# A change to a kernel

A Trainium2 kernel in raw Bass. Each change is traced through the code before it is run; then its result is given, and at the end why.

## The inputs

From the reference program:

~~~python
D_MODEL = 1024
BATCH = 1
SEQ = 512
DEPTH = 1
D_CONV = D_MODEL
CONV_WIDTH = 3
HEAD_DIM = 64
N_HEADS = D_MODEL // HEAD_DIM
N_KV_HEADS = N_HEADS // 8
GROUP = N_HEADS // N_KV_HEADS
WINDOW = 128
BLOCK = 128
N_BUCKETS = 32
MAX_DISTANCE = 128
D_FF = 4 * D_MODEL
EPS = 1e-6
NEG_INF = -1e30
Q_COLS = N_HEADS * HEAD_DIM
KV_COLS = N_KV_HEADS * HEAD_DIM
IN_COLS = 3 * D_CONV + Q_COLS + 2 * KV_COLS + 2 * D_MODEL
SPLITS = (D_CONV, 2 * D_CONV, 3 * D_CONV,
          3 * D_CONV + Q_COLS,
          3 * D_CONV + Q_COLS + KV_COLS,
          3 * D_CONV + Q_COLS + 2 * KV_COLS,
          3 * D_CONV + Q_COLS + 2 * KV_COLS + D_MODEL)
kernel_name = "hybrid_conv_swa_gated_block"
_drawn_inputs = setup_inputs
def setup_inputs(seed: int = 0) -> dict:
    key = jax.random.key(seed)
    ks = jax.random.split(key, 14)
    f32 = jnp.float32
    nrm = lambda k, shape, scale: jax.random.normal(k, shape, f32) * scale
    return {
        "x": nrm(ks[0], (BATCH, SEQ, D_MODEL), 1.0),
        "attn_norm_g": 1.0 + nrm(ks[1], (DEPTH, D_MODEL), 0.05),
        "w_in": nrm(ks[2], (DEPTH, D_MODEL, IN_COLS), D_MODEL ** -0.5),
        "conv_w": nrm(ks[3], (DEPTH, CONV_WIDTH, D_CONV), CONV_WIDTH ** -0.5),
        "w_conv_out": nrm(ks[4], (DEPTH, D_CONV, D_MODEL), D_CONV ** -0.5),
        "attn_sinks": nrm(ks[5], (DEPTH, N_HEADS), 0.5),
        "rel_bias": nrm(ks[6], (N_BUCKETS, N_HEADS), 0.5),
        "w_attn_out": nrm(ks[7], (DEPTH, Q_COLS, D_MODEL), Q_COLS ** -0.5),
        "w_o": nrm(ks[8], (DEPTH, D_MODEL, D_MODEL), D_MODEL ** -0.5),
        "mlp_norm_g": 1.0 + nrm(ks[9], (DEPTH, D_MODEL), 0.05),
        "w_up": nrm(ks[10], (DEPTH, D_MODEL, D_FF), D_MODEL ** -0.5),
        "w_down": nrm(ks[11], (DEPTH, D_FF, D_MODEL), D_FF ** -0.5),
        "final_norm_g": 1.0 + nrm(ks[12], (D_MODEL,), 0.05),
    }
def setup_inputs(seed=0):
    import zlib
    import numpy as np
    out = dict(_drawn_inputs(seed))
    spreads = {}
    factors = {'attn_sinks': 8.0}
    for name, (base, spread) in spreads.items():
        noise = np.random.default_rng([zlib.crc32(name.encode()), seed]).standard_normal(out[name].shape)
        drawn = base * np.exp(spread * noise) if base else spread * noise
        out[name] = __import__('jax').numpy.asarray(drawn.astype(out[name].dtype))
    for name, factor in factors.items():
        out[name] = (out[name] * factor).astype(out[name].dtype)
    return out
~~~

## The kernel

This version passes the check below. Parts that the changes do not touch are left out, as marked.

~~~python
from contextlib import ExitStack
import numpy as np
import concourse.bass as bass
from concourse import mybir
F32 = mybir.dt.float32
F32R = mybir.dt.float32r
ALU = mybir.AluOpType
ACT = mybir.ActivationFunctionType
P = 128
D = 1024
T = 512
KT = D // P
TB = T // P
HEADS, KV, HD = 16, 2, 64
# ... lines 15 to 17 left out
EPS, NEG = 1e-6, -1e30
SCALE = HD ** -0.5
# ... lines 20 to 22 left out
COL_GA = COL_GC + D
SC = 256
S_KV, S_Q = 0, 1
S_MIX = S_Q + 4
# ... lines 27 to 33 stand in the diff
    ratio = np.log(np.maximum(n, exact).astype(np.float32) / exact) / np.log(MAX_DIST / exact)
    large = np.minimum(exact + (ratio * (BUCKETS - exact)).astype(np.int32), BUCKETS - 1)
    return np.where(n < exact, n, large)
# ... lines 37 to 42 left out
def raw_slot(c):
# ... lines 44 to 47 left out
    if c < 2 * S_OUT:
        return (c - 2 * S_MIX) % 3
    return (0, 1, 3, 2)[(c - 2 * S_OUT) % 4]
def raw_uses(c):
# ... lines 52 to 66 stand in the diff
    def __init__(self, reg, first, end):
        self.reg, self.first, self.end = reg, first, end
def at(f, x, step, it):
    if isinstance(it, int):
        return f(x + step * it)
    v = [f(x + step * i) for i in range(it.first, it.end)]
    slope = v[1] - v[0]
    assert all(b - a == slope for a, b in zip(v, v[1:]))
    return it.reg * slope + (v[0] - slope * it.first)
def keys_of(n):
    return ((1,), P) if isinstance(n, int) and n == 0 else ((0, 1), 0)
def index(it):
    return it if isinstance(it, int) else it.reg
def first_of(it):
    return it if isinstance(it, int) else it.first
def build(nc, x, attn_norm_g, w_in, conv_w, w_conv_out, attn_sinks, rel_bias, w_attn_out, w_o,
          mlp_norm_g, w_up, w_down, final_norm_g, out):
    ctx = ExitStack()
    with ctx:
        base = -(-nc.sbuf_base // 64) * 64
        top = [base]
        def place(name, shape, dt=F32, offset=None):
            size = 4 * int(np.prod(shape[1:]))
            if offset is None:
# ... lines 91 to 96 stand in the diff
        qa_at = top[0]
# ... lines 98 to 104 stand in the diff
        khi = place("khi", [P, KV, T], F32R)
        vnat = place("vnat", [P, TB, KV * HD])
        xn = place("xn", [P, TB, D], offset=one_at)
        ysplit = place("ysplit", [P, 2, KT, T], F32R, offset=one_at)
        top[0] = max(top[0], one_at + 4 * 2 * KT * T)
        two_at = top[0]
        klo = place("klo", [P, KV, T], F32R)
        pr = place("pr", [P, 2, 4, 2 * P])
        pt = place("pt", [P, 2, 2, 4 * P], F32R)
        vs = place("vs", [P, 2, KV, 2, HD], F32R)
# ... lines 115 to 135 stand in the diff
        top_m = place("top_m", [P, 2, 4])
        neg_m = place("neg_m", [P, 2, 4])
        snk_d = place("snk_d", [P, 2, 4])
        den = place("den", [P, 2, 4])
        tot = place("tot", [P, 2, 4])
# ... lines 141 to 147 stand in the diff
        x_in = [sem(f"x_in{b}") for b in range(TB)]
        raw_in = [sem(f"raw_in{i}") for i in range(4)]
        rows_in, table_in, bias_out, bias_in, res_in, out_done = (
            sem(n) for n in ("rows_in", "table_in", "bias_out", "bias_in", "res_in", "out_done"))
        hi_ready, lo_ready, row_part = sem("hi_ready"), sem("lo_ready"), sem("row_part")
        half_ready = [sem(f"half_ready{j}") for j in range(2)]
        free_act = [sem(f"free_act{j}") for j in range(2)]
# ... lines 155 to 161 left out
        qk_ready, logits, shift_ready, exp_ready = (sem(n) for n in
                                                    ("qk_ready", "logits", "shift_ready", "exp_ready"))
        tot_ready, rec_ready, p_ready = sem("tot_ready"), sem("rec_ready"), sem("p_ready")
        t_ready, pt_hi, pt_ready, pv_ready, pv_out = (sem(n) for n in
                                                      ("t_ready", "pt_hi", "pt_ready", "pv_ready", "pv_out"))
        low_out = sem("low_out")
        sp_hi, sp_ready = sem("sp_hi"), sem("sp_ready")
# ... lines 169 to 180 stand in the diff
        def wait_apart(eng, s, value):
            wait(eng, s, value)
            if not isinstance(value, int):
                eng.sem_inc(passed, 1)
        def f32(ap):
# ... lines 186 to 191 stand in the diff
            def load_chunk(c, step, it, src):
                its = [it] if isinstance(it, int) else range(it.first, it.end)
                backs = [raw_back(c + step * i) for i in its]
                n = raw_slot(c + step * first_of(it))
                assert all(raw_slot(c + step * i) == n for i in its)
                if backs[0] is not None:
                    wait_apart(sp, lo_ready, at(lambda v: v - min(backs) + 1, c, step, it))
                dst = raw[n][:, :].rearrange("p (k n) -> p k n", k=src.shape[1])
                sp.dma_start(dst, src).then_inc(raw_in[n], 16)
            def load_t(s, step, it, w, col):
                v = w.rearrange("(k p) n -> p k n", p=P)
                for a in range(2):
                    load_chunk(2 * s + a, 2 * step, it, v[:, 4 * a:4 * a + 4, cols(col, SC)])
            def load_row(s, step, it, w, row_tile, col):
                v = w.rearrange("(k p) n -> p k n", p=P)
                for a in range(2):
                    load_chunk(2 * s + a, 2 * step, it, v[:, cols(row_tile + 2 * a, 2), col:col + 512])
# ... lines 209 to 225 left out
            with sp.Fori(0, 4) as n:
                it = Pass(n, 0, 4)
                load_t(S_OUT, 4, it, w_in, n * SC + COL_GC)
                load_t(S_OUT + 1, 4, it, w_conv_out, n * SC)
                load_t(S_OUT + 2, 4, it, w_in, n * SC + COL_GA)
# ... lines 231 to 245 stand in the diff
        @block.gpsimd
        def _(pool):
            g = nc.gpsimd
            g.memset(ident[:, :], 0.0).then_inc(ident_step, 1)
            g.memset(eps[:, :], EPS).then_inc(ident_step, 1)
# ... lines 251 to 268 left out
        def _(pe):
            mm = nc.tensor.matmul
            def transposed_strip(s, step, it, t, tstep, rhs, hooks={}, k_wait=None,
                                 bank_wait=None, by_chunk=False, swapped=False):
                first = first_of(it)
                w = wgt[weight_slot(s + step * first)][:, :, :].rearrange("p c (k n) -> p c k n", k=KT)
                quarters = [(j, e) for j in range(2) for e in range(2)]
                if by_chunk:
                    quarters = [(j, e) for e, j in quarters]
# ... lines 278 to 298 left out
            def row_strip(s, step, it, m, ch, kh, lhs, k_wait=None, hooks={}):
                w = wgt[weight_slot(s + step * first_of(it))][:, :, :].rearrange("p c (k n) -> p c k n", k=4)
                for b in range(TB):
                    acc = bank[4 + b if ch == 0 else b]
                    if kh == 0 and (not isinstance(m, int) or m > 0):
                        wait(pe, row_free, 8 * (m - 1) + (4 * ch + b + 1))
                    for kk in range(4):
                        k = 4 * kh + kk
                        if b == 0 and kk % 2 == 0:
                            wait(pe, lo_ready, at(lambda v: 2 * v + kk // 2 + 1, s, step, it))
                        if b == 0 and k_wait:
                            k_wait(k)
                        lh = lhs[:, 0, k, b * P:(b + 1) * P]
                        ll = lhs[:, 1, k, b * P:(b + 1) * P]
                        mm(acc[:, :], lh, w[:, 0, kk, :], start=(k == 0), stop=False)
                        mm(acc[:, :], ll, w[:, 0, kk, :], start=False, stop=False)
                        last = mm(acc[:, :], lh, w[:, 1, kk, :], start=False, stop=(k == KT - 1))
                        if k == KT - 1:
                            last.then_inc(row_ready, 1)
                        elif kk == 3 and b == TB - 1:
                            last.then_inc(row_part, 1)
                    for f in hooks.get(b, ()):
                        f()
# ... lines 322 to 406 left out
            def branch_group(it, hooks={}):
                transposed_strip(S_OUT, 4, it, 17, 4, h, hooks=hooks)
                transposed_strip(S_OUT + 1, 4, it, 18, 4, ysplit,
                                 k_wait=lambda k: pe.wait_ge(sp_ready, k // 4 + 1) if k % 4 == 0 else None)
                transposed_strip(S_OUT + 2, 4, it, 19, 4, h)
                transposed_strip(S_OUT + 3, 4, it, 20, 4, asplit,
                                 k_wait=lambda k: pe.wait_ge(sp_ready, k // 4 + 3) if k % 4 == 0 else None)
# ... lines 414 to 416 left out
            def residual_transposes(b, ch):
                pe.wait_ge(row_free, 4 * ch + b + 1)
                if ch == 0 and b == 0:
                    pe.wait_ge(row_free, TB)
                if ch == 1 and b == 0:
                    pe.wait_ge(h2_ready, 4)
                for f in range(4):
                    last = nc.tensor.transpose(bank[4 + f][:, b * P:(b + 1) * P],
                                               res[:, b, 512 * ch + f * P:512 * ch + (f + 1) * P], ident[:, :])
                last.then_inc(rt_ready, 1)
            def rt(b, ch):
                return lambda: residual_transposes(b, ch)
            row_strip(S_WO, 0, 0, 0, 0, 0, mix, k_wait=lambda k: pe.wait_ge(mix_ready, k + 1))
# ... lines 430 to 448 stand in the diff
            def slot_free(s, step, it):
# ... lines 450 to 462 stand in the diff
                    c, c1 = 2 * s + e, 2 * s1 + e
                    wait(act, raw_in[raw_slot(c1)], at(lambda v: 16 * raw_uses(v), c, 2 * step, it))
                    if e == 0:
                        slot_free(s - 2, step, it)
                    a(wgt[weight_slot(s1)][:, 0, 1024 * e:1024 * e + 1024], raw[raw_slot(c1)][:, :],
                      ACT.Copy).then_inc(hi_ready, 1)
            act.dma_start(prow[0:KT, :], attn_norm_g.rearrange("a (k p) -> (a k) p", p=P)).then_inc(rows_in, 16)
            act.dma_start(prow[KT:2 * KT, :], mlp_norm_g.rearrange("a (k p) -> (a k) p", p=P)).then_inc(rows_in, 16)
            act.dma_start(prow[2 * KT:5 * KT, :], conv_w.rearrange("a t (k p) -> (a t k) p", p=P)).then_inc(rows_in, 16)
            scratch = tz[:, :, :].rearrange("p a n -> p (a n)")[:, 0:D]
            act.wait_ge(ident_step, 2)
            a(rms[:, 0, 0:1], eps[:, :], ACT.Sqrt)
            for b in range(TB):
                act.wait_ge(x_in[b], 16)
                a(ta[:, :, :].rearrange("p a n -> p (a n)"), xn[:, b, :], ACT.Square,
                  accum_out=ssq[:, b:b + 1]).then_inc(sq_done, 1)
# ... lines 479 to 491 left out
            for kg in range(KV):
                for up in range(2):
                    a(khi[HD * up:HD * up + HD, kg, :], bank[1][HD * kg:HD * kg + HD, :], ACT.Copy,
                      scale=SCALE).then_inc(k_hi, 1)
# ... lines 496 to 600 left out
            def norm_hi(ch):
                act.wait_ge(rt_ready, TB * (ch + 1))
                for f in range(4):
                    k = 4 * ch + f
                    a(h[:, 0, k, :], bank[4 + f][:, :], ACT.Copy, scale=pcol[:, g2 + k:g2 + k + 1]).then_inc(h2_hi, 1)
# ... lines 606 to 660 stand in the diff
            def lo_chunks(s, step=0, it=0, chunks=(0, 1)):
                s1 = s + step * first_of(it)
                for e in chunks:
                    wait(dve, hi_ready, at(lambda w: 2 * w + e + 1, s, step, it))
                    w = wgt[weight_slot(s1)]
                    v.tensor_tensor(w[:, 1, 1024 * e:1024 * e + 1024], raw[raw_slot(2 * s1 + e)][:, :],
                                    f32(w[:, 0, 1024 * e:1024 * e + 1024]), ALU.subtract).then_inc(lo_ready, 1)
# ... lines 668 to 683 left out
            for kg in range(KV):
                src = slice(HD * kg, HD * kg + HD)
# ... lines 686 to 843 left out
            def norm_lo(ch):
                for f in range(4):
                    k = 4 * ch + f
                    dve.wait_ge(h2_hi, k + 1)
                    v.scalar_tensor_tensor(out=h[:, 1, k, :], in0=bank[4 + f][:, :], scalar=pcol[:, g2 + k:g2 + k + 1],
                                           in1=f32(h[:, 0, k, :]), op0=ALU.mult, op1=ALU.subtract).then_inc(h2_ready, 1)
            def add_mixers(ch):
                for b in range(TB):
# ... lines 852 to 912 stand in the diff
    import concourse.bacc as bacc
    from concourse.bass_utils import run_bass_kernel_spmd
# ... lines 915 to 926 left out
~~~

## The check

Each version is built for the chip and then run in the instruction-level simulator with its race detector on. The run must end, and the outputs must be finite and agree with the reference within bounds. A version can fail by a data race, a semaphore race, a deadlock, NaN or inf, wrong values, a read of memory that it has not written, or a refusal by the build. The simulator fills memory that was never written with NaN and refuses most reads of bytes that still belong to an earlier tile.

## Change 1, to the kernel above

~~~diff
--- before.py
+++ after.py
@@ -27,7 +27,14 @@
 S_OUT = S_MIX + 3 * 4
 S_WO = S_OUT + 4 * 4
 S_MLP = S_WO + 4
-STRIPS = S_MLP + 8 * 4
+QUARTERS = 4
+UPS = 4
+PRODUCTS = ("M1", "N2", "M6", "M5", "M7", "M3", "N4")
+M1, N2, M6, M5, M7, M3, N4 = range(7)
+PER_QUARTER = UPS + 7
+SPLITS_AHEAD = 4
+S_SLOT = (0, 1, 2, 3, 0, 1, 2)
+DRAINS = 7
 def t5_bucket(dist):
     n = np.maximum(dist, 0)
     exact = BUCKETS // 2
@@ -52,15 +59,23 @@
     return sum(raw_slot(x) == raw_slot(c) for x in range(c + 1))
 def raw_back(c):
     return next((d for d in range(1, c + 1) if raw_slot(c - d) == raw_slot(c)), None)
-KINDS = (["kv"] + ["q"] * 4 + ["c", "x", "b"] * 4 + ["gc", "co", "ga", "ao"] * 4 + ["up"] * 16)
+KINDS = (["kv"] + ["q"] * 4 + ["c", "x", "b"] * 4 + ["gc", "co", "ga", "ao"] * 4)
 FREES = {"kv": "AD", "q": "AD", "c": "AA", "x": "DD", "b": "DD", "gc": "AA", "co": "DD", "ga": "AA",
-         "ao": "DD", "up": "AA"}
-def row_matrix(s):
-    if S_WO <= s < S_MLP:
-        return 0
-    return (s - S_MLP) // 8 + 1 if s >= S_MLP and (s - S_MLP) % 8 >= 4 else None
+         "ao": "DD"}
 def transposed_before(s):
-    return sum(row_matrix(x) is None for x in range(s))
+    return min(s, S_WO)
+def raw_homes(q):
+    at = {"u0": 0, "u1": 1, "u2": 2, "u3": 3, "B11": 4, "B12": 5, "B22": 6, "B21": 7}
+    for _ in range(q):
+        at = {"u0": at["u3"], "u1": at["B11"], "u2": at["B21"], "u3": at["u1"],
+              "B11": at["u0"], "B12": at["B12"], "B22": at["B22"], "B21": at["u2"]}
+    at["T1"], at["T2"], at["T4"], at["T3"] = at["u0"], at["u1"], at["u2"], at["B12"]
+    return at
+MOVING = ("B11", "B21", "T2", "T1", "T3", "B22", "T4")
+LOADS = ("u0", "u1", "u2", "u3", "B11", "B12", "B22", "B21")
+def loads_into(q, name):
+    home = raw_homes(q)[name]
+    return sum(raw_homes(i)[x] == home for i in range(q + 1) for x in LOADS)
 def frees(engine, half, t):
     return sum(FREES[KINDS[x]][half] == engine for x in range(t + 1))
 class Pass:
@@ -91,6 +106,7 @@
                 offset = top[0]
                 top[0] = -(-(offset + size) // 64) * 64
             return nc.alloc_sbuf_tensor_at(name, shape, dt, offset=offset)
+        ring_at = top[0]
         raw = [place(f"raw{i}", [P, 1024]) for i in range(4)]
         wgt = [place(f"wgt{i}", [P, 2, 2048], F32R) for i in range(3)]
         h = place("h", [P, 2, KT, T], F32R)
@@ -98,7 +114,7 @@
         qa = place("qa", [P, KT, T])
         y = place("y", [P, KT, T])
         mix = place("mix", [P, 2, KT, T], F32R, offset=qa_at)
-        hid = place("hid", [P, 2, KT, T], F32R, offset=qa_at)
+        hid = place("hid", [P, KT, T], offset=qa_at)
         one_at = top[0]
         bias = place("bias", [P, HEADS, 2 * P])
         qs = place("qs", [P, KT, 2, P], F32R)
@@ -115,21 +131,37 @@
         pv_low = place("pv_low", [HD, T])
         asplit = place("asplit", [P, 2, KT, T], F32R, offset=two_at)
         res = place("res", [P, TB, D], offset=two_at)
-        gfin = place("gfin", [P, D], offset=two_at + 4 * TB * D)
+        slot_at = [qa_at + 4 * KT * T, qa_at + 6 * KT * T, two_at + 4 * TB * D, two_at + 4 * TB * D + 2 * KT * T]
+        s_sum_tile = [place(f"s_sum_tile{i}", [P, 4, 2 * P], offset=o + 2 * 4 * 4 * P) for i, o in enumerate(slot_at)]
+        s_hi_tile = [place(f"s_hi_tile{i}", [P, 4, 2 * P], F32R, offset=o) for i, o in enumerate(slot_at)]
+        s_lo_tile = [place(f"s_lo_tile{i}", [P, 4, 2 * P], F32R, offset=o + 2 * 4 * 4 * P) for i, o in enumerate(slot_at)]
         top[0] = max(top[0], two_at + 4 * 2 * KT * T)
         ta = place("ta", [P, 2, T])
+        tz_at = top[0]
         tz = place("tz", [P, 2, T + 2])
+        rbc = place("rbc", [P, TB, P], offset=tz_at + 4 * T)
+        ty_at = top[0]
         ty = place("ty", [P, 2, T])
+        gfin = place("gfin", [P, D], offset=ty_at)
+        BUF = 4 * 2048
+        home_at = [one_at, one_at + 2 * BUF, ring_at + 4 * BUF, ring_at + 6 * BUF,
+                   ring_at, ring_at + BUF, ring_at + 2 * BUF, ring_at + 3 * BUF]
+        high_at = [one_at + BUF, one_at + 3 * BUF, ring_at + 5 * BUF, ring_at + 7 * BUF]
+        home_raw = [place(f"home_raw{i}", [P, 2048], offset=o) for i, o in enumerate(home_at)]
+        home_lo = [place(f"home_lo{i}", [P, 2048], F32R, offset=o) for i, o in enumerate(home_at)]
+        high = [place(f"high{i}", [P, 2048], F32R, offset=o) for i, o in enumerate(high_at)]
         ident = place("ident", [P, P])
-        prow = place("prow", [5 * KT, P])
         pcol = place("pcol", [P, 5 * KT])
         rbt = place("rbt", [HEADS, BUCKETS])
+        rrow_at = top[0]
+        prow = place("prow", [5 * KT, P])
         ext = place("ext", [HEADS, 3 * P])
+        rrow = place("rrow", [P, T], offset=rrow_at)
         sink = place("sink", [P, HEADS])
         eps = place("eps", [P, 1])
         ssq = place("ssq", [P, TB])
         rms = place("rms", [P, 2, TB])
-        ss2 = place("ss2", [P, TB])
+        ss2 = place("ss2", [P, 3, TB])
         rr2 = place("rr2", [P, 2, TB])
         ss3 = place("ss3", [P, 2, TB])
         rms3 = place("rms3", [P, 3, TB])
@@ -141,7 +173,10 @@
         rec = place("rec", [P, 2, 4])
         g1, g2 = 0, KT
         bias_rows = nc.dram_tensor("bias_rows", (HEADS, 3 * P), F32)
-        bank = [ctx.enter_context(nc.psum_tensor(f"bank{i}", [P, T], F32)) for i in range(8)]
+        pair = [ctx.enter_context(nc.psum_tensor(f"pair{i}", [P, 2, T], F32)) for i in range(4)]
+        bank = [pair[i // 2][:, i % 2, :] for i in range(8)]
+        R_CHAIN, R_FIVE, R_TWO = 1, 2, 3
+        REGION = {M1: R_CHAIN, N2: R_TWO, M6: R_CHAIN, M5: R_FIVE, M7: R_CHAIN, M3: R_FIVE, N4: R_CHAIN}
         B_SC, B_PT, B_PV, B_VT = 2, 4, 6, 7
         def sem(name):
             return ctx.enter_context(nc.semaphore(name))
@@ -169,12 +204,18 @@
         mix_f, mix_hi, mix_ready = sem("mix_f"), sem("mix_hi"), sem("mix_ready")
         row_ready, row_free = sem("row_ready"), sem("row_free")
         rt_ready, h2_hi, h2_ready = sem("rt_ready"), sem("h2_hi"), sem("h2_ready")
-        ss2_ready, rr2_step = sem("ss2_ready"), sem("rr2_step")
-        sqr, hid_hi, hid_ready = sem("sqr"), sem("hid_hi"), sem("hid_ready")
+        ss2_ready, rr2_step, rbc_ready = sem("ss2_ready"), sem("rr2_step"), sem("rbc_ready")
+        rrow_t, rrow_ready = sem("rrow_t"), sem("rrow_ready")
+        home_in = [sem(f"home_in{i}") for i in range(8)]
+        m_hi, m_lo, t_sum = sem("m_hi"), sem("m_lo"), sem("t_sum")
+        up_done = [sem(f"up_done{j}") for j in range(2)]
+        relu_done = [sem(f"relu_done{j}") for j in range(2)]
+        squared, s_sum, s_hi, s_lo = sem("squared"), sem("s_sum"), sem("s_hi"), sem("s_lo")
+        prod, drained, gfin_in = sem("prod"), sem("drained"), sem("gfin_in")
         passed = sem("passed")
         root_done, root3_part, root3_done = sem("root_done"), sem("root3_part"), sem("root3_done")
         ss3_ready, gained, fin_step = sem("ss3_ready"), sem("gained"), sem("fin_step")
-        out_left, out_right = sem("out_left"), sem("out_right")
+        out_early, out_late = sem("out_early"), sem("out_late")
         def wait(eng, s, value):
             if not isinstance(value, int) or value > 0:
                 eng.wait_ge(s, value)
@@ -186,6 +227,17 @@
             return ap.bitcast(F32)
         def cols(start, size):
             return bass.ds(start, size)
+        def wait_used(eng, n):
+            if n >= 0:
+                q, i = divmod(n, PER_QUARTER)
+                if i < UPS:
+                    eng.wait_ge(up_done[1], UPS * q + i + 1)
+                else:
+                    eng.wait_ge(prod, 14 * q + 2 * (i - UPS) + 2)
+        def corner(i, j):
+            return res[:, 2 * i:2 * i + 2, 512 * j:512 * j + 512]
+        def early(b):
+            return 0 if b < 2 else 1
         block = ctx.enter_context(nc.Block())
         @block.sync
         def _(sp):
@@ -231,15 +283,49 @@
                 load_t(S_OUT + 3, 4, it, w_attn_out, n * SC)
             for i in range(4):
                 load_row(S_WO + i, 0, 0, w_o, 4 * (i % 2), 512 * (i // 2))
-            with sp.Fori(0, 4) as i:
-                it = Pass(i, 0, 4)
-                for u in range(4):
-                    load_t(S_MLP + u, 8, it, w_up, i * D + SC * u)
-                for u in range(4):
-                    load_row(S_MLP + 4 + u, 8, it, w_down, i * KT + 4 * (u % 2), 512 * (u // 2))
+            def load_up(q, u):
+                home = raw_homes(q)[f"u{u}"]
+                src = w_up.rearrange("(k p) n -> p k n", p=P)[:, :, cols(q * D + SC * u, SC)]
+                sp.dma_start(home_raw[home][:, :].rearrange("p (k n) -> p k n", k=KT), src).then_inc(home_in[home], 16)
+            def load_down(q, kh, nh):
+                home = raw_homes(q)[f"B{kh + 1}{nh + 1}"]
+                src = w_down.rearrange("(k p) n -> p k n", p=P)[:, cols(q * KT + 4 * kh, 4), 512 * nh:512 * nh + 512]
+                sp.dma_start(home_raw[home][:, :].rearrange("p (k n) -> p k n", k=4), src).then_inc(home_in[home], 16)
+            sp.wait_ge(half_ready[1], transposed_before(S_OUT + 13) + 1)
+            load_up(0, 0)
+            load_up(0, 1)
+            sp.wait_ge(row_part, 1)
+            load_up(0, 2)
+            sp.wait_ge(row_part, 2)
+            load_up(0, 3)
+            sp.wait_ge(lo_ready, 2 * S_MLP)
+            load_down(0, 0, 0)
+            load_down(0, 0, 1)
+            sp.wait_ge(row_ready, 8)
+            load_down(0, 1, 1)
+            load_down(0, 1, 0)
+            for q in range(1, QUARTERS):
+                n = PER_QUARTER * (q - 1) + UPS
+                wait_used(sp, n - 1)
+                load_up(q, 0)
+                wait_used(sp, n + M1)
+                load_up(q, 1)
+                wait_used(sp, n + N2)
+                load_up(q, 2)
+                wait_used(sp, n + M6)
+                load_up(q, 3)
+                wait_used(sp, n + M5)
+                load_down(q, 0, 0)
+                wait_used(sp, n + M7)
+                load_down(q, 0, 1)
+                wait_used(sp, n + M3)
+                load_down(q, 1, 1)
+                wait_used(sp, n + N4)
+                load_down(q, 1, 0)
+            sp.dma_start(gfin[:, :], bass.AP(final_norm_g.tensor, 0, [[0, P], [1, D]])).then_inc(gfin_in, 16)
             for b in range(TB):
-                for ch in range(2):
-                    sp.wait_ge((out_left, out_right)[ch], b + 1)
+                for ch in (early(b), 1 - early(b)):
+                    sp.wait_ge(out_early if ch == early(b) else out_late, b + 1)
                     sp.dma_start(out[b * P:(b + 1) * P, 512 * ch:512 * ch + 512],
                                  res[:, b, 512 * ch:512 * ch + 512]).then_inc(out_done, 16)
             sp.wait_ge(out_done, 16 * 2 * TB)
@@ -430,19 +516,71 @@
             row_strip(S_WO + 1, 0, 0, 0, 0, 1, mix, k_wait=lambda k: pe.wait_ge(mix_ready, k + 1))
             row_strip(S_WO + 2, 0, 0, 0, 1, 0, mix, hooks={1: [rt(0, 0), rt(1, 0)], 2: [rt(2, 0), rt(3, 0)]})
             row_strip(S_WO + 3, 0, 0, 0, 1, 1, mix, hooks={1: [rt(0, 1)], 2: [rt(1, 1)], 3: [rt(2, 1)]})
-            def mlp_quarter(it, hooks={}):
-                for u in range(4):
-                    transposed_strip(S_MLP + u, 8, it, 33 + u, 4, h, hooks=hooks if u == 0 else {},
-                                     by_chunk=isinstance(it, int) and u == 0,
-                                     k_wait=lambda k: pe.wait_ge(h2_ready, k + 1) if u == 0 else None,
-                                     bank_wait=lambda j: pe.wait_ge(row_free, index(it) * 8 + (5 + j))
-                                     if u == 0 else None)
-                for u in range(4):
-                    row_strip(S_MLP + 4 + u, 8, it, index(it) + 1, u // 2, u % 2, hid,
-                              k_wait=lambda k: pe.wait_ge(hid_ready, index(it) * 8 + (k + 1)) if u < 2 else None)
-            mlp_quarter(0, {0: [rt(3, 1)]})
-            with pe.Fori(1, 4) as i:
-                mlp_quarter(Pass(i, 1, 4))
+            def row_transposes():
+                pe.wait_ge(rbc_ready, 1)
+                for b in range(TB):
+                    last = nc.tensor.transpose(bank[7][:, b * P:(b + 1) * P], rbc[:, b, :], ident[:, :])
+                last.then_inc(rrow_t, 1)
+            def up_strip(q, u):
+                n = PER_QUARTER * q + u
+                whi = high[n % SPLITS_AHEAD][:, :].rearrange("p (k n) -> p k n", k=KT)
+                wlo = home_lo[raw_homes(q)[f"u{u}"]][:, :].rearrange("p (k n) -> p k n", k=KT)
+                pe.wait_ge(m_lo, n + 1)
+                first = n == 0
+                quarters = [(j, e) for e in range(2) for j in range(2)] if first else \
+                    [(j, e) for j in range(2) for e in range(2)]
+                for at_, (j, e) in enumerate(quarters):
+                    if e == 0 and first:
+                        pe.wait_ge(row_free, 5 + j)
+                    elif e == 0:
+                        pe.wait_ge(relu_done[j], UPS * q + u)
+                    for k in range(4 * e, 4 * e + 4):
+                        if first and j == 0:
+                            pe.wait_ge(h2_ready, k + 1)
+                        wh, wl = whi[:, k, j * P:(j + 1) * P], wlo[:, k, j * P:(j + 1) * P]
+                        mm(bank[j], wh, h[:, 0, k, :], start=(k == 0), stop=False)
+                        mm(bank[j], wh, h[:, 1, k, :], start=False, stop=False)
+                        last = mm(bank[j], wl, h[:, 0, k, :], start=False, stop=(k == KT - 1))
+                    if e == 1:
+                        last.then_inc(up_done[j], 1)
+                    if first and at_ == 0:
+                        residual_transposes(3, 1)
+                    if first and at_ == 1:
+                        row_transposes()
+            def product(q, i, fresh):
+                n = PER_QUARTER * q + UPS + i
+                slot = S_SLOT[i]
+                thi = high[n % SPLITS_AHEAD][:, :].rearrange("p (k n) -> p k n", k=4)
+                tlo = home_lo[raw_homes(q)[MOVING[i]]][:, :].rearrange("p (k n) -> p k n", k=4)
+                pe.wait_ge(m_lo, n + 1)
+                pe.wait_ge(s_lo, 7 * q + i + 1)
+                for b in range(2):
+                    acc = pair[REGION[i]][:, b, :]
+                    for k in range(4):
+                        sh, sl = s_hi_tile[slot][:, k, b * P:(b + 1) * P], s_lo_tile[slot][:, k, b * P:(b + 1) * P]
+                        mm(acc, sh, thi[:, k, :], start=(fresh and k == 0), stop=False, skip_group_check=not fresh)
+                        mm(acc, sl, thi[:, k, :], start=False, stop=False, skip_group_check=not fresh)
+                        last = mm(acc, sh, tlo[:, k, :], start=False, stop=(k == 3), skip_group_check=not fresh)
+                    last.then_inc(prod, 1)
+            for q in range(QUARTERS):
+                for u in range(UPS):
+                    up_strip(q, u)
+                if q == 0:
+                    pe.wait_ge(row_free, 2 * TB)
+                    pe.wait_ge(rrow_ready, 1)
+                wait(pe, drained, DRAINS * q)
+                more = 1 if q == QUARTERS - 1 else 0
+                product(q, M1, True)
+                product(q, N2, q == 0)
+                pe.wait_ge(drained, DRAINS * q + 1)
+                product(q, M6, False)
+                product(q, M5, True)
+                pe.wait_ge(drained, DRAINS * q + 2 + more)
+                product(q, M7, False)
+                pe.wait_ge(drained, DRAINS * q + 3 + more)
+                product(q, M3, False)
+                pe.wait_ge(drained, DRAINS * q + 5 + more)
+                product(q, N4, True)
         @block.scalar
         def _(act):
             a = nc.scalar.activation
@@ -450,13 +588,12 @@
                 s1 = s + step * first_of(it)
                 if s1 < 0:
                     return
-                m = row_matrix(s1)
-                if m is None:
+                if s1 < S_WO:
                     wait(act, half_ready[1], at(lambda v: transposed_before(v) + 1, s, step, it))
                 elif (s1 - S_WO) % 2 == 0:
-                    wait(act, row_part, at(lambda v: 2 * row_matrix(v) + (v - S_WO) % 4 // 2 + 1, s, step, it))
+                    act.wait_ge(row_part, (s1 - S_WO) // 2 + 1)
                 else:
-                    wait(act, row_ready, at(lambda v: 8 * row_matrix(v) + 4 * ((v - S_WO) % 4 // 2) + 4, s, step, it))
+                    act.wait_ge(row_ready, 4 * ((s1 - S_WO) // 2) + 4)
             def hi_chunks(s, step=0, it=0, chunks=(0, 1)):
                 s1 = s + step * first_of(it)
                 for e in chunks:
@@ -606,55 +743,109 @@
             hi_chunks(S_WO + 1)
             act.wait_ge(half_ready[1], transposed_before(S_WO))
             act.dma_start(res[:, :, :], x.rearrange("(b p) n -> p b n", p=P)).then_inc(res_in, 16)
-            act.dma_start(gfin[:, :], bass.AP(final_norm_g.tensor, 0, [[0, P], [1, D]])).then_inc(res_in, 16)
             hi_chunks(S_WO + 2)
             hi_chunks(S_WO + 3)
             norm_hi(0)
-            hi_chunks(S_MLP)
+            def high_part(n):
+                q, i = divmod(n, PER_QUARTER)
+                name = f"u{i}" if i < UPS else MOVING[i - UPS]
+                home = raw_homes(q)[name]
+                if name[0] == "T":
+                    act.wait_ge(t_sum, 4 * q + ("T1", "T2", "T3", "T4").index(name) + 1)
+                else:
+                    act.wait_ge(home_in[home], 16 * loads_into(q, name))
+                if n < SPLITS_AHEAD:
+                    wait(act, row_part, n - 1)
+                wait_used(act, n - SPLITS_AHEAD)
+                a(high[n % SPLITS_AHEAD][:, :], home_raw[home][:, :], ACT.Copy).then_inc(m_hi, 1)
+            high_part(0)
+            high_part(1)
+            def square_part(ch, b):
+                act.wait_ge(row_free, 4 * ch + b + 1)
+                if 4 * ch + b:
+                    act.wait_ge(ss2_ready, 4 * ch + b)
+                a(scratch[:, 0:512], res[:, b, 512 * ch:512 * ch + 512], ACT.Square,
+                  accum_out=ss2[:, ch, b:b + 1]).then_inc(ss2_ready, 1)
+            for ch in range(2):
+                for b in range(TB):
+                    square_part(ch, b)
+            act.wait_ge(rr2_step, 1)
+            a(rr2[:, 0, :], ss2[:, 2, :], ACT.Sqrt, bias=eps[:, :], scale=1.0 / D).then_inc(rr2_step, 1)
             norm_hi(1)
-            def mlp_quarter(it, first=False, last=False):
-                for u in range(4):
-                    hi_chunks(S_MLP + u + 1, 8, it)
-                    for j in range(2):
-                        act.wait_ge(half_ready[j], at(lambda v: v + 1, 33 + u, 4, it))
-                        a(ta[:, j, :], bank[j][:, :], ACT.Relu).then_inc(free_act[j], 1)
-                        act.wait_ge(sqr, index(it) * 8 + (2 * u + j + 1))
-                        a(hid[:, 0, 2 * u + j, :], ty[:, j, :], ACT.Copy).then_inc(hid_hi, 1)
-                    if first and u == 0:
-                        for b in range(TB):
-                            act.wait_ge(ss2_ready, b) if b else None
-                            a(scratch, res[:, b, :], ACT.Square, accum_out=ss2[:, b:b + 1]).then_inc(ss2_ready, 1)
-                for u in range(4):
-                    if not (last and u == 3):
-                        hi_chunks(S_MLP + u + 5, 8, it)
-                    if last and u == 1:
-                        for b in range(TB):
-                            act.wait_ge(row_free, 8 * 4 + b + 1)
-                            if b:
-                                act.wait_ge(ss3_ready, b)
-                            a(scratch[:, 0:512], res[:, b, 0:512], ACT.Square,
-                              accum_out=ss3[:, 0, b:b + 1]).then_inc(ss3_ready, 1)
-                        act.wait_ge(ss3_ready, TB)
-                        a(rms3[:, 0, :], ss3[:, 0, :], ACT.Identity, bias=eps[:, :],
-                          scale=1.0 / D).then_inc(root3_part, 1)
-                    if last and u == 3:
-                        act.wait_ge(root3_part, 1)
-                        for b in range(TB):
-                            act.wait_ge(row_free, 8 * 4 + 4 + b + 1)
-                            act.wait_ge(ss3_ready, TB + b)
-                            a(scratch[:, 0:512], res[:, b, 512:D], ACT.Square,
-                              accum_out=ss3[:, 1, b:b + 1]).then_inc(ss3_ready, 1)
-                            act.wait_ge(ss3_ready, TB + b + 1)
-                            a(rms3[:, 1, b:b + 1], ss3[:, 1, b:b + 1], ACT.Sqrt, bias=rms3[:, 0, b:b + 1],
-                              scale=1.0 / D).then_inc(root3_done, 1)
-                            act.wait_ge(gained, b + 1)
-                            act.wait_ge(fin_step, b + 1)
-                            a(res[:, b, 0:512], res[:, b, 0:512], ACT.Copy,
-                              scale=rms3[:, 2, b:b + 1]).then_inc(out_left, 1)
-            mlp_quarter(0, first=True)
-            with act.Fori(1, 3) as i:
-                mlp_quarter(Pass(i, 1, 3))
-            mlp_quarter(3, last=True)
+            act.wait_ge(rrow_t, 1)
+            a(rrow[:, :], bank[7], ACT.Copy).then_inc(rrow_ready, 1)
+            def square(q, u, j):
+                act.wait_ge(relu_done[j], UPS * q + u + 1)
+                if u + j == 0:
+                    wait(act, s_lo, 7 * q)
+                a(hid[:, 2 * u + j, :], ta[:, j, :], ACT.Square).then_inc(squared, 1)
+            def a_part(i, j):
+                return hid[:, 4 * j:4 * j + 4, 2 * P * i:2 * P * i + 2 * P]
+            def s_high(q, i):
+                slot = S_SLOT[i]
+                src = {M1: a_part(0, 0), N2: a_part(0, 1), M6: s_sum_tile[2], M5: s_sum_tile[3],
+                       M7: a_part(1, 0), M3: a_part(0, 1), N4: a_part(1, 1)}[i]
+                if i in (M1, N2, N4):
+                    act.wait_ge(squared, 8 * q + (4 if i == M1 else 8))
+                else:
+                    act.wait_ge(s_sum, 4 * q + {M7: 1, M6: 2, M5: 3, M3: 4}[i])
+                if i >= M7:
+                    act.wait_ge(prod, 14 * q + 2 * (i - 4) + 2)
+                elif q:
+                    act.wait_ge(prod, 14 * (q - 1) + {M1: 2 * M7, N2: 2 * M3, M6: 2 * N4, M5: 2 * M5}[i] + 2)
+                a(s_hi_tile[slot][:, :, :], src[:, :, :], ACT.Copy, scale=-1.0 if i == M1 else 1.0).then_inc(s_hi, 1)
+            for q in range(QUARTERS):
+                n = PER_QUARTER * q
+                high_part(n + 2)
+                square(q, 0, 0)
+                square(q, 0, 1)
+                high_part(n + 3)
+                high_part(n + UPS + M1)
+                square(q, 1, 0)
+                square(q, 1, 1)
+                s_high(q, M1)
+                square(q, 2, 0)
+                square(q, 2, 1)
+                high_part(n + UPS + N2)
+                high_part(n + UPS + M6)
+                square(q, 3, 0)
+                square(q, 3, 1)
+                s_high(q, N2)
+                s_high(q, M6)
+                high_part(n + UPS + M5)
+                s_high(q, M5)
+                high_part(n + UPS + M7)
+                s_high(q, M7)
+                high_part(n + UPS + M3)
+                s_high(q, M3)
+                high_part(n + UPS + N4)
+                s_high(q, N4)
+                if q < QUARTERS - 1:
+                    high_part(n + PER_QUARTER)
+                    high_part(n + PER_QUARTER + 1)
+            def sum_squares(b, ch, part):
+                a(scratch[:, 0:512], res[:, b, 512 * ch:512 * ch + 512], ACT.Square,
+                  accum_out=ss3[:, part, b:b + 1]).then_inc(ss3_ready, 1)
+            for b in range(TB):
+                act.wait_ge(drained, DRAINS * 3 + (2 if b < 2 else 5))
+                if b:
+                    act.wait_ge(ss3_ready, b)
+                sum_squares(b, early(b), 0)
+            act.wait_ge(ss3_ready, TB)
+            a(rms3[:, 0, :], ss3[:, 0, :], ACT.Identity, bias=eps[:, :], scale=1.0 / D).then_inc(root3_part, 1)
+            act.wait_ge(root3_part, 1)
+            for b in range(TB):
+                act.wait_ge(drained, DRAINS * 3 + (7 if b < 2 else 6 + b))
+                act.wait_ge(ss3_ready, TB + b)
+                sum_squares(b, 1 - early(b), 1)
+                act.wait_ge(ss3_ready, TB + b + 1)
+                a(rms3[:, 1, b:b + 1], ss3[:, 1, b:b + 1], ACT.Sqrt, bias=rms3[:, 0, b:b + 1],
+                  scale=1.0 / D).then_inc(root3_done, 1)
+                act.wait_ge(gained, b + 1)
+                act.wait_ge(fin_step, b + 1)
+                ch = early(b)
+                a(res[:, b, 512 * ch:512 * ch + 512], res[:, b, 512 * ch:512 * ch + 512], ACT.Copy,
+                  scale=rms3[:, 2, b:b + 1]).then_inc(out_early, 1)
         @block.vector
         def _(dve):
             v = nc.vector
@@ -852,61 +1043,156 @@
                     dve.wait_ge(row_ready, 4 * ch + b + 1)
                     r = res[:, b, 512 * ch:512 * ch + 512]
                     v.tensor_tensor(r, bank[4 + b if ch == 0 else b][:, :], r, ALU.add).then_inc(row_free, 1)
+            def low_part(n):
+                q, i = divmod(n, PER_QUARTER)
+                home = raw_homes(q)[f"u{i}" if i < UPS else MOVING[i - UPS]]
+                dve.wait_ge(m_hi, n + 1)
+                v.tensor_tensor(home_lo[home][:, :], home_raw[home][:, :], f32(high[n % SPLITS_AHEAD][:, :]),
+                                ALU.subtract).then_inc(m_lo, 1)
             lo_chunks(S_WO + 1)
-            dve.wait_ge(res_in, 32)
+            dve.wait_ge(res_in, 16)
             lo_chunks(S_WO + 2)
             add_mixers(0)
             lo_chunks(S_WO + 3)
             norm_lo(0)
-            lo_chunks(S_MLP)
+            low_part(0)
+            low_part(1)
             add_mixers(1)
+            dve.wait_ge(ss2_ready, 2 * TB)
+            v.tensor_tensor(ss2[:, 2, :], ss2[:, 0, :], ss2[:, 1, :], ALU.add).then_inc(rr2_step, 1)
+            dve.wait_ge(rr2_step, 2)
+            v.reciprocal(rr2[:, 1, :], rr2[:, 0, :]).then_inc(rr2_step, 1)
+            dve.wait_ge(rr2_step, 3)
+            v.tensor_copy(rbc[:, :, :], rr2[:, 1, :].rearrange("p (b n) -> p b n", n=1).to_broadcast([P, TB, P])
+                          ).then_inc(rbc_ready, 1)
             norm_lo(1)
-            def add_mlp(i, ch, b):
-                wait(dve, row_ready, i * 8 + (8 + 4 * ch + b + 1))
-                r = res[:, b, 512 * ch:512 * ch + 512]
-                v.scalar_tensor_tensor(out=r, in0=bank[4 + b if ch == 0 else b][:, :], scalar=rr2[:, 1, b:b + 1],
-                                       in1=r, op0=ALU.mult, op1=ALU.add).then_inc(row_free, 1)
+            dve.wait_ge(rrow_ready, 1)
+            def relu(q, u, j):
+                n = 8 * q + 2 * u + j
+                dve.wait_ge(up_done[j], UPS * q + u + 1)
+                if n >= 2:
+                    dve.wait_ge(squared, n - 1)
+                v.scalar_tensor_tensor(out=ta[:, j, :], in0=bank[j], scalar=0.0, in1=rrow[:, :], op0=ALU.max,
+                                       op1=ALU.mult).then_inc(relu_done[j], 1)
+            def a_part(i, j):
+                return hid[:, 4 * j:4 * j + 4, 2 * P * i:2 * P * i + 2 * P]
+            def s_low(q, i):
+                slot = S_SLOT[i]
+                dve.wait_ge(s_hi, 7 * q + i + 1)
+                if i == M1:
+                    v.scalar_tensor_tensor(out=s_lo_tile[slot][:, :, :], in0=a_part(0, 0), scalar=-1.0,
+                                           in1=f32(s_hi_tile[slot][:, :, :]), op0=ALU.mult,
+                                           op1=ALU.subtract).then_inc(s_lo, 1)
+                    return
+                src = {N2: a_part(0, 1), M6: s_sum_tile[2], M5: s_sum_tile[3],
+                       M7: a_part(1, 0), M3: a_part(0, 1), N4: a_part(1, 1)}[i]
+                v.tensor_tensor(s_lo_tile[slot][:, :, :], src[:, :, :], f32(s_hi_tile[slot][:, :, :]),
+                                ALU.subtract).then_inc(s_lo, 1)
+            def in_home(q, name):
+                dve.wait_ge(home_in[raw_homes(q)[name]], 16 * loads_into(q, name))
+                return home_raw[raw_homes(q)[name]][:, :]
+            def sum_of(q, name):
+                return home_raw[raw_homes(q)[name]][:, :]
+            def drain(q, k, corner_, region, op, after):
+                dve.wait_ge(prod, 14 * q + 2 * after + 2)
+                wait(dve, drained, DRAINS * q + k)
+                v.tensor_tensor(corner_, corner_, pair[region][:, :, :], op).then_inc(drained, 1)
             def final_norm(b):
                 dve.wait_ge(root3_done, b + 1)
                 v.reciprocal(rms3[:, 2, b:b + 1], rms3[:, 1, b:b + 1]).then_inc(fin_step, 1)
                 dve.wait_ge(fin_step, b + 1)
-                r = res[:, b, 512:D]
-                v.scalar_tensor_tensor(out=r, in0=r, scalar=rms3[:, 2, b:b + 1], in1=gfin[:, 512:D],
-                                       op0=ALU.mult, op1=ALU.mult).then_inc(out_right, 1)
-            def mlp_quarter(it, first=False, last=False):
-                i = index(it)
-                for u in range(4):
-                    lo_chunks(S_MLP + u + 1, 8, it)
-                    for j in range(2):
-                        dve.wait_ge(free_act[j], at(lambda w: frees("A", j, w), 33 + u, 4, it))
-                        v.tensor_tensor(ty[:, j, :], ta[:, j, :], ta[:, j, :], ALU.mult).then_inc(sqr, 1)
-                        wait(dve, sqr, i * 8 + (2 * u + j + 1))
-                        wait(dve, hid_hi, i * 8 + (2 * u + j + 1))
-                        v.tensor_tensor(hid[:, 1, 2 * u + j, :], ty[:, j, :], f32(hid[:, 0, 2 * u + j, :]),
-                                        ALU.subtract).then_inc(hid_ready, 1)
-                    if first and u == 0:
-                        dve.wait_ge(ss2_ready, TB)
-                        v.tensor_scalar(rr2[:, 0, :], ss2[:, :], 1.0 / D, EPS, ALU.mult, ALU.add).then_inc(rr2_step, 1)
-                        dve.wait_ge(rr2_step, 1)
-                        v.reciprocal(rr2[:, 1, :], rr2[:, 0, :]).then_inc(rr2_step, 1)
-                        dve.wait_ge(rr2_step, 2)
-                for u in range(4):
-                    if not (last and u == 3):
-                        lo_chunks(S_MLP + u + 5, 8, it)
-                    if last and u == 2:
-                        for b in range(TB):
-                            dve.wait_ge(ss3_ready, b + 1)
-                            r = res[:, b, 0:512]
-                            v.tensor_tensor(r, r, gfin[:, 0:512], ALU.mult).then_inc(gained, 1)
-                    if u % 2 == 1:
-                        for b in range(TB):
-                            add_mlp(i, u // 2, b)
-                            if last and u == 3:
-                                final_norm(b)
-            mlp_quarter(0, first=True)
-            with dve.Fori(1, 3) as i:
-                mlp_quarter(Pass(i, 1, 3))
-            mlp_quarter(3, last=True)
+                ch = 1 - early(b)
+                r = res[:, b, 512 * ch:512 * ch + 512]
+                v.scalar_tensor_tensor(out=r, in0=r, scalar=rms3[:, 2, b:b + 1], in1=gfin[:, 512 * ch:512 * ch + 512],
+                                       op0=ALU.mult, op1=ALU.mult).then_inc(out_late, 1)
+            def gain(b):
+                dve.wait_ge(ss3_ready, b + 1)
+                ch = early(b)
+                r = res[:, b, 512 * ch:512 * ch + 512]
+                v.tensor_tensor(r, r, gfin[:, 512 * ch:512 * ch + 512], ALU.mult).then_inc(gained, 1)
+            for q in range(QUARTERS):
+                n = PER_QUARTER * q
+                last = q == QUARTERS - 1
+                if q:
+                    drain(q - 1, 6, corner(1, 0), R_CHAIN, ALU.add, N4)
+                low_part(n + 2)
+                relu(q, 0, 0)
+                relu(q, 0, 1)
+                low_part(n + 3)
+                b11 = in_home(q, "B11")
+                wait_used(dve, n)
+                v.tensor_tensor(sum_of(q, "T1"), b11, in_home(q, "B12"), ALU.add).then_inc(t_sum, 1)
+                low_part(n + UPS + M1)
+                relu(q, 1, 0)
+                relu(q, 1, 1)
+                b22 = in_home(q, "B22")
+                wait_used(dve, n + 1)
+                dve.wait_ge(t_sum, 4 * q + 1)
+                v.tensor_tensor(sum_of(q, "T2"), sum_of(q, "T1"), b22, ALU.add).then_inc(t_sum, 1)
+                v.tensor_tensor(sum_of(q, "T3"), sum_of(q, "T3"), b22, ALU.add).then_inc(t_sum, 1)
+                dve.wait_ge(squared, 8 * q + 4)
+                v.tensor_tensor(a_part(1, 0), a_part(1, 0), a_part(0, 0), ALU.subtract).then_inc(s_sum, 1)
+                s_low(q, M1)
+                relu(q, 2, 0)
+                relu(q, 2, 1)
+                b21 = in_home(q, "B21")
+                wait_used(dve, n + 2)
+                dve.wait_ge(t_sum, 4 * q + 2)
+                v.tensor_tensor(sum_of(q, "T4"), sum_of(q, "T2"), b21, ALU.add).then_inc(t_sum, 1)
+                low_part(n + UPS + N2)
+                low_part(n + UPS + M6)
+                relu(q, 3, 0)
+                relu(q, 3, 1)
+                s_low(q, N2)
+                dve.wait_ge(squared, 8 * q + 8)
+                dve.wait_ge(s_sum, 4 * q + 1)
+                if q:
+                    wait_used(dve, n - PER_QUARTER + UPS + N4)
+                v.tensor_tensor(s_sum_tile[2][:, :, :], a_part(1, 1), a_part(1, 0), ALU.subtract).then_inc(s_sum, 1)
+                if q:
+                    wait_used(dve, n - PER_QUARTER + UPS + M5)
+                dve.wait_ge(s_sum, 4 * q + 2)
+                v.tensor_tensor(s_sum_tile[3][:, :, :], a_part(0, 0), s_sum_tile[2][:, :, :],
+                                ALU.subtract).then_inc(s_sum, 1)
+                dve.wait_ge(s_hi, 7 * q + N2 + 1)
+                v.tensor_tensor(a_part(0, 1), a_part(0, 1), s_sum_tile[2][:, :, :], ALU.subtract).then_inc(s_sum, 1)
+                s_low(q, M6)
+                drain(q, 0, corner(0, 0), R_CHAIN, ALU.subtract, M1)
+                low_part(n + UPS + M5)
+                s_low(q, M5)
+                if last:
+                    dve.wait_ge(prod, 14 * q + 2 * N2 + 2)
+                    dve.wait_ge(drained, DRAINS * q + 1)
+                    v.tensor_tensor(corner(0, 0), corner(0, 0), pair[R_TWO][:, :, :], ALU.add).then_inc(drained, 1)
+                more = 1 if last else 0
+                low_part(n + UPS + M7)
+                s_low(q, M7)
+                drain(q, 1 + more, corner(0, 1), R_CHAIN, ALU.add, M6)
+                low_part(n + UPS + M3)
+                s_low(q, M3)
+                drain(q, 2 + more, corner(1, 1), R_FIVE, ALU.add, M5)
+                low_part(n + UPS + N4)
+                s_low(q, N4)
+                drain(q, 3 + more, corner(1, 1), R_CHAIN, ALU.add, M7)
+                drain(q, 4 + more, corner(1, 0), R_CHAIN, ALU.subtract, M7)
+                if not last:
+                    low_part(n + PER_QUARTER)
+                if last:
+                    dve.wait_ge(gfin_in, 16)
+                    for b in range(TB):
+                        gain(b)
+                drain(q, 5 + more, corner(0, 1), R_FIVE, ALU.add, M3)
+                if not last:
+                    low_part(n + PER_QUARTER + 1)
+            for b in range(2):
+                final_norm(b)
+            for b in range(2):
+                dve.wait_ge(prod, 14 * (QUARTERS - 1) + 2 * N4 + b + 1)
+                dve.wait_ge(drained, DRAINS * QUARTERS + b)
+                r = res[:, 2 + b, 0:512]
+                v.tensor_tensor(r, r, pair[R_CHAIN][:, b, :], ALU.add).then_inc(drained, 1)
+            for b in range(2, TB):
+                final_norm(b)
 INPUTS = ["x", "attn_norm_g", "w_in", "conv_w", "w_conv_out", "attn_sinks", "rel_bias", "w_attn_out", "w_o",
           "mlp_norm_g", "w_up", "w_down", "final_norm_g"]
 def kernel(**inputs):
~~~

### Trace

1. Hunks in order.
- Constants: `STRIPS` goes; `PRODUCTS`, `PER_QUARTER = 11`, `SPLITS_AHEAD`, `S_SLOT`, `DRAINS = 7` arrive.
- Helpers: `raw_homes`, `MOVING`, `loads_into`; "up" leaves `KINDS`, and `row_matrix` goes.
- Placement: `hid` loses its split axis; `s_*_tile`, `rbc`, `rrow`, `home_raw`, `home_lo`, `high` overlay older tiles; `gfin` moves onto `ty`; `ss2` grows.
- PSUM: `pair[4]` of two banks each, with `bank[i]` as views; regions 1, 2, 3 are banks 2-3, 4-5, 6-7.
- Semaphores: `rbc_ready`, `rrow_t`, `rrow_ready`, `home_in`, `m_hi`, `m_lo`, `t_sum`, `up_done`, `relu_done`, `squared`, `s_*`, `prod`, `drained`, `gfin_in`, `out_early`, `out_late`.
- SP: whole-home loads. PE: `row_transposes`, `up_strip`, `product`. ACT: `slot_free`, `high_part`, `square_part`, `square`, `s_high`, closing sums. DVE: `low_part`, statistics, `relu`, `s_low`, sums, `drain`, `final_norm`.

2. Do the overlays fit their bytes per partition? `raw` is 4*4096 and `wgt` is 3*16384, 65536 in all, which is 8 `BUF`. Homes 2 to 7 and highs 2 and 3 fill that range. Homes 0 and 1 with highs 0 and 1 fill the 32768 of `ysplit`. `hid` takes 16384 at `qa_at`; slots at +16384 and +24576 each hold 4096 high and 4096 low. `res` is 16384, followed by two more slots, ending at 32768. `rbc` ends at `tz_at + 4096`, inside `tz`'s 4112. `rrow` is 2048, exactly 512 + 1536 of `prow` and `ext`. The overlays fit.

3. Homes per quarter. At q=0, u0..u3 are 0..3 and B11, B12, B22, B21 are 4..7. T1 lands in u0's home 0 after `wait_used(dve, n)`, T2 in home 1 after n+1, T4 in home 2 after n+2, and T3 in B12's home 5. At q=1, u0=3, u1=4, u2=7, u3=1, B11=0, B12=5, B22=6, B21=2. The SP waits match: u0 waits for u3's use; u1 for M1, whose operand was B11; u2 for N2, B21; u3 for M6, T2; B11 for M5, T1; B12 for M7, T3; B22 for M3, B22; B21 for N4, T4. `loads_into(1, "u0")` counts u3 of q=0 and u0 of q=1, so `home_in[3]` must reach 32. One home's loads are serialised by use, so the counts are sound.

4. First loads over old tiles. `load_up(0, 2)` goes to home 2, in `wgt1`, after `row_part >= 1`; home 3, in `wgt2`, follows `row_part >= 2`. The definition of `weight_slot` is left out, so which output strip occupies each tile cannot be confirmed. ACT's `wait(act, row_part, n - 1)` uses the same two thresholds for highs 2 and 3. No fault is shown there.

5. Does the up projection start on free banks? For n=0, `pe.wait_ge(row_free, 5 + j)` releases banks 0 and 1 after the mixer additions for b=0 and b=1. Later strips wait for `relu_done[j]`, the completed read of the bank. For q=0, u=1, that value is 1, given by `relu(0, 0, j)`. Good.

6. The inverse root has a PSUM home of its own to check. `row_transposes` does `pe.wait_ge(rbc_ready, 1)` and then four transposes into `bank[7][:, b * P:(b + 1) * P]`, covering columns 0..511. What does bank 7 hold at that time? `residual_transposes(b, ch)` writes `bank[4 + f]` for f=0..3, so for ch=1 and f=3 it fills bank 7 with the residual tile for k=7. Its readers are `norm_hi(1)` on ACT and `norm_lo(1)` on DVE, each ending with f=3 on bank 7.

7. PE order at n=0: `quarters` is (0,0), (1,0), (0,1), (1,1) as (j,e). After the first, `residual_transposes(3, 1)` completes bank 7 and brings `rt_ready` to 8. The second has j=1, so `if first and j == 0` skips its h2 wait. Then `at_ == 1` calls `row_transposes`. The highest `h2_ready` value PE has waited for is 4, from k=3 of the first quarter. The waits for 5 to 8 belong to (0,1), issued after the row transposes.

8. Could `rbc_ready` imply that bank 7 has been read? DVE issues `add_mixers(1)`, the `ss2` sum, the reciprocal, then `tensor_copy(rbc...)` with `.then_inc(rbc_ready, 1)`, and only after it `norm_lo(1)`. Its f=3 instruction waits `h2_hi >= 8` and reads `bank[7]`. Thus `rbc_ready = 1` precedes that read in DVE program order. ACT does the Sqrt that raises `rr2_step` to 2 and then `norm_hi(1)`; nothing in the reciprocal chain waits for `norm_hi(1)`. ACT's `wait_ge(rrow_t, 1)` guards reading the new contents but protects none of the old ones.

9. Is there some other ordering from the two readers back to PE? `rt_ready` runs from PE to ACT. `row_free >= 8` comes from `add_mixers(1)`, before the reads. `rrow_ready` comes after the transposes. No edge exists. PE's writes of bank 7 and the f=3 reads by ACT and DVE are therefore unordered, over the same bytes. The Trainium skill's PSUM page says that two engines touching the same bank and quadrant at once raise a collision, and it asks for a semaphore guard per bank. If the write lands first, k=7 of `h` also takes the broadcast inverse root instead of the residual.

10. Could a hang come before it? DVE's chain needs `ss2_ready` 8, which ACT produces before `norm_hi(1)` from `row_free` 1..8. PE's `rt(3,1)` needs `row_free` 8 and no rbc value. Every wait up to this point can be met, so the run reaches the conflict.

11. Later places. At q=0, N2 writes banks 6 and 7 only after `rrow_ready` and after `h2_ready` 8 in (0,1). `product(q, N2, q == 0)` keeps region 3 accumulating, and it is read once in the last quarter after `prod` 14*3+4. `drained` at the end of a non-final quarter is 6, plus the deferred `drain(q - 1, 6, ...)`, 7, which matches PE's `DRAINS * q` before M1. The final quarter has eight drains before the split additions: k=0, the region 3 add, then 2..6 gives seven, so `drained` is 28; the two split additions wait for 28 and 29. These counts agree.

12. Forecast: the first fault is the rewrite of bank 7 by `row_transposes` with `norm_hi(1)` and `norm_lo(1)` still to read it. The missing edge exists on every schedule and all deciding lines are printed. The race detector should report it before wrong values are compared.

Verdict before the run: it fails with a data race (chance of passing: 4 in 100).

### Result

The version failed with a data race.

~~~text
PsumBankConflict: PSUM bank conflict (core 0): Activation READ(pair3) and the earlier PE WRITE(pair3) both use PSUM bank 7, partitions 0-31, and nothing orders them: the earlier instruction is PE instruction #2177 and engine Activation is only synchronized with PE instructions through #2161.
Prior Instruction I-2000 :  PE Matmult out=[dt.float32@pair3_set+896:[[1024, 128], [1, 128]]] in=[dt.float32@ident_111_set:[[128, 128], [1, 128]], dt.float32@rbc_88_set+384:[[512, 128], [1, 128]]] start_tensor_calc=True stop_tensor_calc=True is_transpose=True tile_size=(128, 128) tile_position=(0, 0)  update:S[rrow_t]++1
Current Instruction I-4058 : ACT Activation out=[dt.float32r@h_56_set+3584:[[8192, 128], [1, 512]]] in=[dt.float32@pair3_set+512:[[1024, 128], [1, 512]], 0, dt.float32@pcol_112_set+15:[[40, 128], [1, 1]], 0] func=ActivationFunctionType.Copy  update:S[h2_hi]++1
~~~

## Trying a fix

Steps 8 and 9 found this: `I-2000` is the last row transpose, bumping `rrow_t`; `I-4058` is `norm_hi(1)` at k=7 (`h_56_set+3584`, 7*512), still reading bank 7. PE needs `h2_ready` 8, which follows both readers through `h2_hi`.

~~~diff
--- before.py
+++ after.py
@@ -519,4 +519,5 @@
             def row_transposes():
                 pe.wait_ge(rbc_ready, 1)
+                pe.wait_ge(h2_ready, KT)
                 for b in range(TB):
                     last = nc.tensor.transpose(bank[7][:, b * P:(b + 1) * P], rbc[:, b, :], ident[:, :])
~~~

The eighth `h2_ready` increment comes from DVE's own bank 7 read, after `h2_hi` 8, so both old reads precede the transposes. No cycle arises: `norm_hi(1)` needs `rt_ready` 8, given by `residual_transposes(3, 1)` earlier on PE, and neither norm half waits for `rrow_t`. The counts after it are unchanged. The remaining risk is a hidden fault in the overlays on weight tiles, whose slot function is left out, or in the numerical bounds. Chance of passing: 79 in 100.

The patched version passed the check.

The run confirms that `pe.wait_ge(h2_ready, KT)` orders both bank 7 readers before the row transposes, and that the printed overlays and counts close under this check; the patched version was not run on a chip. The patch cures the fault and keeps the change whole. It gives up the overlap of these transposes with `norm_hi(1)` and `norm_lo(1)`. Calling `row_transposes` after quarter (0,1), whose waits reach 8, would do too (not run).

## Why change 1 failed

The deciding rule, from the Trainium skill's PSUM page and the check's message, is to guard a bank and quadrant by semaphore, not by address. Before the change, the first `w_down` row strip with `ch == 0` was the next writer of bank 7. It followed the up strips, whose `k_wait` likely reached `h2_ready` 8 (the body is partly left out). A chip can be harmed: overlapping accesses raise `PSUM_COLLISION`, and an early write replaces the residual data that `h` takes from bank 7 (not run).

The trace in hindsight. Steps 6 to 9 decided it. The message confirms the missing edge to Activation; the DVE pair is shown by the code only.

One step is false. Step 11 says "eight drains before the split additions"; the code gives seven, k=0, the region 3 add and 2 to 6, as its own next words count. Its totals of 28 and 29 hold.

Step 4 rested on the left-out `weight_slot`. The patched version keeps those thresholds and the drain waits, so under this check they close.

To carry over. When a change writes new data into a PSUM bank that held other data, find every access by another engine to that bank and quadrant that may still be under way, the readers of the old contents included, and check that the write is ordered after each, by a wait or a chain of waits. A semaphore for the new operand's readiness may be raised before them.
